# A change to a kernel

A Trainium2 kernel in Tile. Each change is traced through the code before it is run; then its result is given, and at the end why.

## The inputs

From the reference program:

~~~python
D_MODEL = 1024
BATCH = 1
SEQ = 512
DEPTH = 2
GRID_W = 64
CTX_LEN = 256
EPS = 1e-6
CONV_DIM = 512
CONV_K = 31
MLSTM_HEADS = 4
MLSTM_DIM = 1024
MLSTM_HEAD_DIM = MLSTM_DIM // MLSTM_HEADS
MLSTM_CHUNK = 64
M_INIT = -1e30
ATTN_HEADS = 8
ATTN_KV_HEADS = 2
ATTN_GROUP = ATTN_HEADS // ATTN_KV_HEADS
ATTN_HEAD_DIM = 64
ATTN_DIM = ATTN_HEADS * ATTN_HEAD_DIM
KV_DIM = ATTN_KV_HEADS * ATTN_HEAD_DIM
Q_BLOCK = 128
ROPE_THETA = 10000.0
D_FF = 2816
FFN_CONV_K = 3
N_BRANCH = 3
IN_SIZES = (2 * CONV_DIM, 3 * MLSTM_DIM, MLSTM_DIM, 4 * MLSTM_HEADS, ATTN_DIM, KV_DIM, KV_DIM, N_BRANCH * D_MODEL)
N_IN = sum(IN_SIZES)
kernel_name = "hybrid_conv_mlstm_gqa_prefix_dit_block"
_drawn_inputs = setup_inputs
def setup_inputs(seed: int = 0) -> dict:
    key = jax.random.key(seed)
    ks = jax.random.split(key, 32)
    f32 = jnp.float32
    D = D_MODEL
    L = DEPTH
    def nrm(i, shape, scale):
        return jax.random.normal(ks[i], shape, f32) * scale
    fb = jnp.linspace(3.0, 6.0, MLSTM_HEADS, dtype=f32)
    zh = jnp.zeros((MLSTM_HEADS,), f32)
    gate_base = jnp.concatenate([zh, fb, zh, fb])
    return {
        "x": nrm(0, (BATCH, SEQ, D), 1.0),
        "c": nrm(1, (BATCH, D), 1.0),
        "ctx": nrm(2, (BATCH, CTX_LEN, D), 1.0),
        "c_ctx": nrm(3, (D,), 1.0),
        "ada_w": nrm(4, (L, D, 6 * D), 0.5 * D ** -0.5),
        "ada_b": nrm(5, (L, 6 * D), 0.02),
        "norm1_w": 1.0 + nrm(6, (L, D), 0.02),
        "norm2_w": 1.0 + nrm(7, (L, D), 0.02),
        "w_in": nrm(8, (L, D, N_IN), D ** -0.5),
        "branch_gate_b": nrm(9, (L, N_BRANCH * D), 0.02),
        "conv_dw_w": nrm(10, (L, CONV_K, CONV_DIM), CONV_K ** -0.5),
        "conv_dw_b": nrm(11, (L, CONV_DIM), 0.02),
        "conv_ln_w": 1.0 + nrm(12, (L, CONV_DIM), 0.02),
        "conv_ln_b": nrm(13, (L, CONV_DIM), 0.02),
        "w_conv_out": nrm(14, (L, CONV_DIM, D), CONV_DIM ** -0.5),
        "mlstm_gate_b": gate_base + nrm(15, (L, 4 * MLSTM_HEADS), 0.1),
        "mlstm_norm_w": 1.0 + nrm(16, (L, MLSTM_DIM), 0.02),
        "w_mlstm_out": nrm(17, (L, MLSTM_DIM, D), MLSTM_DIM ** -0.5),
        "q_norm_w": 1.0 + nrm(18, (L, ATTN_HEAD_DIM), 0.02),
        "k_norm_w": 1.0 + nrm(19, (L, ATTN_HEAD_DIM), 0.02),
        "w_attn_out": nrm(20, (L, ATTN_DIM, D), ATTN_DIM ** -0.5),
        "w_out": nrm(21, (L, D, D), D ** -0.5),
        "ffn_w_up": nrm(22, (L, D, 2 * D_FF), D ** -0.5),
        "ffn_conv_w": nrm(23, (L, FFN_CONV_K, 2 * D_FF), FFN_CONV_K ** -0.5),
        "ffn_conv_b": nrm(24, (L, 2 * D_FF), 0.02),
        "ffn_w_down": nrm(25, (L, D_FF, D), D_FF ** -0.5),
    }
def setup_inputs(seed=0):
    import zlib
    import numpy as np
    out = dict(_drawn_inputs(seed))
    spreads = {}
    factors = {'norm1_w': 7.08,
     'norm2_w': 6.32,
     'branch_gate_b': 8.0,
     'conv_dw_b': 8.0,
     'conv_ln_w': 8.0,
     'conv_ln_b': 8.0,
     'mlstm_norm_w': 8.0,
     'q_norm_w': 8.0,
     'k_norm_w': 8.0,
     'ffn_conv_b': 6.809}
    for name, (base, spread) in spreads.items():
        noise = np.random.default_rng([zlib.crc32(name.encode()), seed]).standard_normal(out[name].shape)
        drawn = base * np.exp(spread * noise) if base else spread * noise
        out[name] = jnp.asarray(drawn.astype(out[name].dtype))
    for name, factor in factors.items():
        out[name] = (out[name] * factor).astype(out[name].dtype)
    return out
~~~

## The kernel

This version passes the check below. Parts that the changes do not touch are left out, as marked.

~~~python
from collections import deque
from contextlib import ExitStack
import numpy as np
import concourse.bass as bass
import concourse.tile as tile
from concourse import mybir
F32 = mybir.dt.float32
F32R = mybir.dt.float32r
AF = mybir.ActivationFunctionType
ALU = mybir.AluOpType
AX = mybir.AxisListType
PSUM = bass.MemoryType.PSUM
DRAM = bass.MemoryType.DRAM
D = 1024
KC = D // 128
L = 512
C = 256
T = L + C
# ... lines 19 to 25 left out
AH = 8
DFF = 2816
NF = DFF // 128
GRID_W = 64
GP = HALF + L + HALF + C + HALF
CW = L + HALF + C
XO, CO = HALF, HALF + L + HALF
NEG = -1e30
O_CONV, O_Q, O_K, O_V, O_O = 0, 1024, 2048, 3072, 4096
O_G, O_AQ, O_AK, O_AV, O_BG = 5120, 5136, 5648, 5776, 5904
UNIT = 4
BLOCKS = (1400, 1368)
# ... lines 38 to 51 stand in the diff
ENGINES = {mybir.EngineType.PE, mybir.EngineType.DVE, mybir.EngineType.Activation, mybir.EngineType.Pool,
           mybir.EngineType.SP}
def span(a, n=128):
    return tuple(range(a, a + n))
def ffn_order(opt):
    out, waiting, i = [], None, 0
    groups = opt["fgroups"]
    for g, n in enumerate(groups):
        for j in range(n):
            if g < len(groups) - 1 and j == min(opt["skew"], n - 1) and waiting:
# ... lines 62 to 66 left out
        waiting = ("down", i, n)
        i += n
    return out + [waiting]
PARS = dict(n1=(0, 8), adab=(8, 48), n2=(56, 8), cb=(64, 4), gb=(68, 1), qw=(69, 1), kw=(70, 1), fw0=(71, 66), fb0=(137, 22),
# ... lines 71 to 152 left out
class Weights:
# ... lines 154 to 158 left out
    def load(self, upto):
        while self.loaded < min(upto, self.units):
            u = self.loaded
            self.raws[u] = self.more(u) if self.shared and u % 2 else \
                self.pool.tile([128, UNIT * 128], F32, tag="raw", bufs=RAW, name=f"raw{self.l}_{u}")
# ... lines 164 to 167 left out
    def split(self, upto):
        if self.next and upto > self.units:
            self.next.split(upto - self.units)
        for u in range(len(self.parts), min(upto, self.units)):
            self.load(u + 1)
            raw = self.raws.pop(u)
            hi = self.pool.tile([128, UNIT * 128], F32R, tag="wh", name=f"wh{self.l}_{u}")
            lo = self.pool.tile([128, UNIT * 128], F32R, tag="wl", name=f"wl{self.l}_{u}")
            self.nc.scalar.activation(out=hi, in_=raw, func=AF.Copy)
            eng = self.nc.vector if self.shared and u % 2 else self.nc.gpsimd
            eng.tensor_tensor(out=lo, in0=raw, in1=hi.bitcast(F32), op=ALU.subtract)
            self.parts[u] = hi, lo
    def take(self, *specs):
        u, j = divmod(len(self.blocks), UNIT)
        if j == 0:
            self.split(u + 1)
        if j <= 1 < j + len(specs):
            self.split(u + SPLITS + 1)
# ... lines 186 to 190 left out
class Filler:
    def __init__(self, each=None):
        self.queue, self.late, self.each = deque(), [], each
    def add(self, *works):
        self.queue.extend(works)
    def chain(self, work):
        n = next(work, None)
        if n is not None:
            self.late.append([n, work])
    def tick(self):
# ... lines 201 to 205 left out
        for w in due:
            self.late.remove(w)
            self.chain(w[1])
# ... lines 209 to 218 left out
    def run(self, n):
        for _ in range(n):
            self.step()
# ... lines 222 to 225 left out
    def drain(self, left=0):
        while self.trim() and len(self.queue) > left:
            self.step()
# ... lines 229 to 231 left out
def build(tc, A):
    nc = tc.nc
    pe, dve, act, pool, sp = nc.tensor, nc.vector, nc.scalar, nc.gpsimd, nc.sync
    plans = []
    with ExitStack() as es:
# ... lines 237 to 239 left out
        wp = es.enter_context(tc.tile_pool(name="wp", bufs=3))
        tp = es.enter_context(tc.tile_pool(name="tp", bufs=1))
        dp = es.enter_context(tc.tile_pool(name="dp", bufs=1, space=DRAM))
        pp = es.enter_context(tc.tile_pool(name="pp", bufs=2, space=PSUM))
        uid = [0]
        def nm(s):
            uid[0] += 1
            return f"{s}_{uid[0]}"
        def alloc(tag, bufs, w, dt=F32):
            return tp.tile([128, w], dt, tag=tag, name=nm(tag), bufs=bufs)
        def big():
            return xp.tile([128, T], F32, tag="big", name=nm("big"))
        def t3(w=T):
            return alloc("t3", 3, w)
        def sg2():
            return alloc("sig", 2, T)
        def tb(dt=F32, w=T):
            return alloc("B", 8, w, dt)
        def tcc(dt=F32, w=T):
            return alloc("C", CB, w, dt)
        def tac(w, dt=F32):
# ... lines 261 to 268 stand in the diff
            return pp.tile([128, w], F32, tag="pv", name=nm("pv"))
        def copy(out, in_):
            act.activation(out=out, in_=in_, func=AF.Copy)
        def gated(out, v, t):
            dve.scalar_tensor_tensor(out=out, in0=t, scalar=1.0, in1=v, op0=ALU.add, op1=ALU.mult)
        def lo_part(out, src, hi, eng=None):
            (eng or dve).tensor_tensor(out=out, in0=src, in1=hi.bitcast(F32), op=ALU.subtract)
        cc = cp.tile([128, KC, 2], F32, name="cc")
        sp.dma_start(out=cc, in_=A["cc"])
        cst = cp.tile([128, NSEL + 16], F32, name="cst")
        sp.dma_start(out=cst, in_=A["cst"])
# ... lines 280 to 284 left out
        for l in range(DEPTH):
            p_ = cp.tile([128, NPRE], F32, name=f"pre{l}")
            sp.dma_start(out=p_, in_=A["par"][l, :, 0:NPRE])
# ... lines 288 to 297 left out
        dve.tensor_tensor(out=cs[:, :, 0:2], in0=csg, in1=cc, op=ALU.mult)
        eps = cp.tile([128, 1], F32, name="eps")
        dve.memset(eps, EPS)
        def layer_pars(l):
            p_ = tp.tile([128, NPAR - NPRE], F32, tag="par", name=nm("par"), bufs=1)
            sp.dma_start(out=p_, in_=A["par"][l, :, NPRE:NPAR])
            pars.append(p_)
            a_ = p_[:, NHALF - NPRE:]
            pool.tensor_scalar(out=a_, in0=a_, scalar1=0.5, scalar2=None, op0=ALU.mult)
# ... lines 307 to 312 left out
        def ada_load(l, vec, k, j):
            r = ada_room(l)[:, 0:512]
            sp.dma_start(out=r, in_=A["aw"][l, vec, k, :, 512 * j:512 * j + 512])
# ... lines 316 to 342 left out
        def ada_first():
# ... lines 344 to 348 left out
            def load(f, vec):
                rs = []
                for k in range(KC):
                    rs.append(next(room)(w=512))
                    sp.dma_start(out=rs[k], in_=A["aw"][0, vec, k, :, 512 * f:512 * f + 512])
# ... lines 354 to 376 left out
        def ada_dve(l, vec, streams=2):
            accs = [[alloc("P", PB, 512) for _ in range(2)] for _ in range(streams)]
# ... lines 379 to 381 left out
            for i, (k, j) in enumerate(order):
                r_, ahead = ahead, ada_load(l, vec, *order[i + 1]) if i + 1 < len(order) else None
                for q in range(streams):
                    a_ = accs[q][j]
                    if k == 0:
                        dve.tensor_scalar(out=a_, in0=r_, scalar1=cs[:, k, q:q + 1], scalar2=None, op0=ALU.mult)
                    else:
                        dve.scalar_tensor_tensor(out=a_, in0=r_, scalar=cs[:, k, q:q + 1], in1=a_, op0=ALU.mult, op1=ALU.add)
# ... lines 390 to 399 left out
        def background(n=1):
            for _ in range(n):
                while pending:
# ... lines 403 to 405 left out
                    except StopIteration:
                        pending.pop(0)
# ... lines 408 to 413 left out
            ps = sm()
            for i, s_ in enumerate(src):
                pe.matmul(ps[:, 0:n], one.to_broadcast([128, 128]), s_[:, a:a + n], start=(i == 0),
                          stop=(i == len(src) - 1))
            return ps
        def spread(src, w, row=0):
            r = sm()
            for g in range(4):
                pe.matmul(r[:, g * w:g * w + w], ident[:, 32 * g + row:32 * g + row + 1].to_broadcast([128, 128]), src[:, 0:w],
                          start=True, stop=True)
            return r
        def send_rows(out, src, w, row=0):
            for g in range(4):
                sp.dma_start(out=out[:, g * w:g * w + w],
                             in_=src[32 * g + row:32 * g + row + 1, 0:w].rearrange("p (o n) -> p o n", o=1).to_broadcast([1, 128, w]))
        def row_sums(srcs, a, w):
            ps = sm()
            for i, s_ in enumerate(srcs):
                for g in range(4):
                    pe.matmul(ps[32 * g:32 * g + 32, 0:w], one.to_broadcast([128, 32]), s_[:, a + g * w:a + g * w + w],
                              start=(i == 0), stop=(i == len(srcs) - 1), tile_position=(0, 32 * g))
            return ps
        def rsqrt(out, sums, scale):
            act.activation(out=out, in_=sums, func=AF.Sqrt, scale=scale, bias=eps)
            dve.reciprocal(out, out)
        def rstd(srcs, a, n, cnt):
            w = n // 4
# ... lines 441 to 460 left out
        class Norm:
            def __init__(self, l, nw, sc0, sh0, opt):
                self.opt = opt
# ... lines 464 to 479 left out
            def scale_early(self, xs, seg):
                o, n, s = seg
                r = rstd([self.acc, self.last[seg]], o, n, D)[:, 0:n]
                for k in range(KC):
                    dve.tensor_tensor(out=xs[k][:, o:o + n], in0=xs[k][:, o:o + n], in1=r, op=ALU.mult)
            def factors(self, k0=0, n=KC):
                if self.amul is None:
                    self.amul = tp.tile([128, KC, 2], F32, tag="amul", name=nm("amul"), bufs=2)
                for q in range(2):
                    dve.scalar_tensor_tensor(out=self.amul[:, k0:k0 + n, q], in0=mods[self.l][:, self.sc0 + k0:self.sc0 + k0 + n, q],
                                             scalar=1.0, in1=par(self.l, self.nw, k0, n), op0=ALU.add, op1=ALU.mult)
# ... lines 491 to 497 left out
            def raw_block(self, xs, seg, k, r=None):
                o, n, s = seg
                y = t3()[:, o:o + n]
                if r is not None:
                    dve.tensor_tensor(out=y, in0=xs[k][:, o:o + n], in1=r[:, 0:n], op=ALU.mult)
# ... lines 503 to 505 left out
            def block_parts(self, y, seg, k):
# ... lines 507 to 509 left out
                lo_part(hl[:, o:o + n], y, hh[:, o:o + n], dve if k in self.opt["dve_lo"] else pool)
# ... lines 511 to 517 left out
            def apply(self, xs, seg, n, each):
# ... lines 519 to 522 left out
                rsqrt(y, ps[:, 0:w], 1.0 / D)
                yield n
                r = spread(y, w)
                y = self.raw_block(xs, seg, 0, r)
                for k in range(KC):
                    yield each
                    y, y0 = self.raw_block(xs, seg, k + 1, r) if k < KC - 1 else None, y
                    self.block_parts(y0, seg, k)
        def accumulate(ps, w, h, k, n_k, sts, segs=None):
            for o, n, s in sts:
                so = o if segs is None else segs[s]
                for i, (w_, h_) in enumerate(((0, 0), (0, 1), (1, 0))):
# ... lines 535 to 541 stand in the diff
                    done(ps)
                yield
        def w_in(cols):
            return [("w_in", k * 128, cols) for k in range(KC)]
        def split(src, w, make, eng=None):
            hi, lo = make(), make()
            copy(hi[:, 0:w], src)
            lo_part(lo[:, 0:w], src, hi[:, 0:w], eng)
            return hi, lo
        xscr = dp.tile([KC, 128, T], F32, name="xscr")
        xs = []
        for k in range(KC):
            t = big()
            sp.dma_start(out=t, in_=A["xt"][k])
            xs.append(t)
        norm = Norm(0, "n1", 8, 0, OPT[0])
        more = lambda u: alloc("P", PB, UNIT * 128)
        W = Weights(nc, A["ws"], 0, wp, more)
        first = ada_first()
        next(first)
# ... lines 562 to 565 left out
        for f in range(2):
            next(first)
# ... lines 568 to 570 left out
        fill = Filler()
        for l in range(DEPTH):
            opt = OPT[l]
            on = lambda name: dict(a=act, d=dve, p=pool)[opt[name]]
# ... lines 575 to 605 left out
            emt = tp.tile([128, T // 256, 128], F32, tag="emt", name=nm("emt"))
# ... lines 607 to 612 left out
            def mgates(gp):
# ... lines 614 to 623 left out
                li, z, e, u, ln, lf, ms, g = [tcc() for _ in range(8)]
# ... lines 625 to 627 left out
                act.activation(out=e[R, :], in_=z[R, :], func=AF.Abs)
# ... lines 629 to 632 left out
                pool.memset(emt, 1.0)
# ... lines 634 to 640 left out
                dve.tensor_tensor(out=e[R, :], in0=e[R, :], in1=u[R, :], op=ALU.mult)
# ... lines 642 to 650 left out
                dve.tensor_tensor_scan(out=g[R, :], data0=rm[R, :], data1=lf[R, :], initial=0.0, op0=ALU.mult, op1=ALU.add)
# ... lines 652 to 669 left out
                dve.tensor_tensor(out=csx[R], in0=css[R].rearrange("p (o n) -> p o n", o=1).to_broadcast([36, 8, 15]),
                                  in1=selrow[R].rearrange("p (n o) -> p n o", o=1).to_broadcast([36, 8, 15]), op=ALU.mult)
                yield 3
                for P_, nat, sc in dirs:
                    dve.tensor_scalar(out=em[P_, nat], in0=ms[P_, sc], scalar1=-88.0, scalar2=-1.0, op0=ALU.max,
                                      op1=ALU.mult)
                yield 2
                for dr in range(2):
                    for i in range(2):
                        g_ = 32 * (2 * dr + i)
                        act.activation(out=emt[g_:g_ + NH], func=AF.Exp,
# ... lines 681 to 705 left out
            def qk_part(h, i):
                w, sts = (tq, own) if i < 2 else (T, both)
                def done(ps):
                    qk_of.setdefault(h, []).append(split(ps[:, 0:w], w, lambda: tb(F32R)))
                return proj(w_in(span((O_Q, O_K)[i // 2] + h * HD + i % 2 * 128)), hs, sts, done)
            def v_proj(h):
                va, vb = mm(), sm()
# ... lines 713 to 739 left out
            def conv_in(i, pa, pg):
# ... lines 741 to 747 left out
                for o, n, s in own:
                    go = XO if s == 0 else CO
                    dve.scalar_tensor_tensor(out=t[:, go:go + n], in0=sg[:, o:o + n], scalar=1.0, in1=pa[:, o:o + n],
                                             op0=ALU.add, op1=ALU.mult)
                a = tac(cw)
                w0 = TAPS * i
                def tap(j):
                    if j == 0:
                        dve.tensor_scalar(out=a, in0=t[:, 0:cw], scalar1=par(l, "cw", w0), scalar2=par(l, "cb", i),
                                          op0=ALU.mult, op1=ALU.add)
                        return
                    dve.scalar_tensor_tensor(out=a, in0=t[:, j:j + cw], scalar=par(l, "cw", w0 + j), in1=a, op0=ALU.mult,
                                             op1=ALU.add)
                taps.extend([lambda j=j: tap(j) for j in range(TAPS)])
# ... lines 762 to 770 left out
            gates = iter(opt["gates"])
            def bgate():
                g = next(gates)
                def done(ps):
                    t = sg2()
                    act.activation(out=t[:, 0:tq], in_=ps[:, 0:tq], func=AF.Tanh, scale=0.5,
                                   bias=par(l, "bg", g[0] * 8 + g[1]))
                    sgs[g] = t
                return proj(w_in(span(O_BG + g[0] * D + g[1] * 128)), hs, own, done)
            rope = []
            def qk_norm(ps, sts, nw, t):
                w = sum(n for _, n, _ in sts)
# ... lines 783 to 786 left out
                for o, n, s in sts:
                    half_sums(sq, o, n)
                yield 4
                for o, n, s in sts:
                    r = half_spread(sq, o, n)
                    dve.tensor_tensor(out=t[:, o:o + n], in0=t[:, o:o + n], in1=r, op=ALU.mult)
# ... lines 793 to 796 left out
                for a in range(4):
                    b = a ^ 1
                    dve.tensor_tensor(out=u[32 * a:32 * a + 32, 0:L], in0=t[32 * b:32 * b + 32, 0:L],
                                      in1=rope[1][32 * b:32 * b + 32, :], op=ALU.mult)
                dve.tensor_tensor(out=t[:, 0:L], in0=t[:, 0:L], in1=rope[0], op=ALU.mult)
                dve.tensor_tensor(out=t[:, 0:L], in0=t[:, 0:L], in1=u[:, 0:L], op=ALU.add)
            ocs = {}
            def chunk(c_):
                def done(ps):
                    ocs[c_] = tgl(T) if c_ < 2 else tb() if c_ == 2 else alloc("rs", 2, T)
                    fill.chain(qk_norm(ps, own, par(l, "qw"), ocs[c_]))
                return proj(w_in(span(O_AQ + c_ * 64, 64) + span(O_AQ + (c_ + 4) * 64, 64)), hs, own, done)
            groups = ([(4, 1)] if wc else []) + [(0, 0), (2, 0)]
            def decay(h, grp, pieces):
                b0, s = grp
                qs = slice(b0 * 128, b0 * 128 + 256)
# ... lines 813 to 816 left out
                yield opt["rows_gap"]
                if s == 0:
                    full = [2, 3] if b0 == 0 else [0, 1]
                    for c_ in range(2):
                        t = tcc()
                        pieces.append((4 + c_, t, 0, 0, 512, 0))
                        pieces.append((full[c_], t, 512, 256 if b0 == 0 else 0, 256, 512))
                t = tcc()
                pieces.append((b0, t, 0, 0, 384, 0))
                pieces.append((b0 + 1, t, 384, 128, 384, 512))
                for masked in (False, True):
                    if masked:
# ... lines 829 to 832 left out
                        yield opt["mask_gap"]
                    for key, t, off, a0, w, _ in pieces:
                        for x in range(w // 128):
                            c0 = a0 + x * 128
                            dr, qb = c0 // 256, b0 + (c0 % 256) // 128
# ... lines 838 to 840 left out
            def scores(grp, q, k, pieces, pair):
                b0, s = grp
                qs = slice(b0 * 128, b0 * 128 + 256)
                ps = sm()
                for n_, (key, t, off, a0, w, _) in enumerate(pieces[2 * pair:2 * pair + 2]):
# ... lines 846 to 852 left out
                for n_, (key, t, off, a0, w, _) in enumerate(pieces[2 * pair:2 * pair + 2]):
                    sc = ps[:, n_ * 256:n_ * 256 + 256]
                    if w == 512:
                        v_ = t[:, off:off + 512].rearrange("p (a n) -> p a n", a=2)
                        dve.scalar_tensor_tensor(out=v_, in0=sc.rearrange("p (o n) -> p o n", o=1).to_broadcast([128, 2, 256]),
                                                 scalar=1.0 / 16, in1=v_, op0=ALU.mult, op1=ALU.mult)
                        continue
                    x = a0
                    while x < a0 + w:
                        n = min(a0 + w, (x // 256 + 1) * 256) - x
                        dst = t[:, off + x - a0:off + x - a0 + n]
                        dve.scalar_tensor_tensor(out=dst, in0=sc[:, x % 256:x % 256 + n], scalar=1.0 / 16, in1=dst,
                                                 op0=ALU.mult, op1=ALU.mult)
                        x += n
            def denominators(grp, pieces):
                acc = alloc("den", 1, 512)
                add = lambda out, a, b: dve.tensor_tensor(out=out, in0=a, in1=b, op=ALU.add)
                if grp[1] == 0:
                    (_, t0, *_), (_, t1, *_) = pieces[0], pieces[2]
                    add(acc, t0[:, 0:512], t1[:, 0:512])
                    for key, t, off, a0, w, _ in (pieces[1], pieces[3], pieces[4], pieces[5]):
                        add(acc[:, a0:a0 + w], acc[:, a0:a0 + w], t[:, off:off + w])
                else:
                    t = pieces[0][1]
                    dve.tensor_copy(acc[:, 0:128], t[:, 0:128])
                    dve.tensor_copy(acc[:, 384:512], t[:, 384 + 256:768])
                    add(acc[:, 128:384], t[:, 128:384], t[:, 384:640])
                return acc
            def normalise(h, i, pieces, acc):
                b0 = groups[i][0]
                parts[h, i] = []
                dps = row_sums([acc], 0, 128)
                dn = alloc("rd", 2, 128)
                act.activation(out=dn, in_=dps[:, 0:128], func=AF.Abs)
                dve.tensor_tensor(out=dn, in0=dn, in1=emt[:, b0 // 2, :], op=ALU.max)
                dve.reciprocal(dn, dn)
                send_rows(acc, dn, 128, h)
                yield opt["norm_gap"]
                for key, t, off, a0, w, mo in pieces:
                    dve.tensor_tensor(out=t[:, off:off + w], in0=t[:, off:off + w], in1=acc[:, a0:a0 + w], op=ALU.mult)
                    if w == 512:
                        pool.tensor_tensor(out=t[:, 0:256], in0=t[:, 0:256], in1=t[:, 256:512], op=ALU.add)
                    elif w == 384:
                        a_, b_ = t[:, off:off + 128], t[:, off + 256:off + 384]
                        pool.tensor_tensor(out=a_ if mo == 0 else b_, in0=a_, in1=b_, op=ALU.add)
                    parts[h, i].append([key, t[:, mo:mo + 256]])
                yield 2
                weight_parts(parts[h, i][:PB])
            def weight_parts(some):
# ... lines 902 to 904 left out
                for _, src, p_ in some:
                    lo_part(p_[:, 256:512], src, p_[:, 0:256])
            def apply_v(ps, parts, ki, v):
                vh, vl = v
                key, _, p_ = parts[ki]
# ... lines 910 to 923 left out
            def head_apply(h, ht, o, n, r):
                for dd in range(2):
                    dve.scalar_tensor_tensor(out=ht[dd][:, o:o + n], in0=ht[dd][:, o:o + n], scalar=par(l, "mnw", 2 * h + dd),
                                             in1=r, op0=ALU.mult, op1=ALU.mult)
                    gated(ht[dd][:, o:o + n], ht[dd][:, o:o + n], sigs[h, dd][:, o:o + n])
            def head_norm(h, ht):
                sq = head_squares(ht, 0, tq)
                yield 4
                w = tq // 4
                ps = row_sums([sq[0]], 0, w)
                y = sq[0][:, 0:w]
                rsqrt(y, ps[:, 0:w], 1.0 / HD)
                r = sq[1][:, 0:tq]
                send_rows(r, y, w)
                yield opt["norm_gap"]
                head_apply(h, ht, 0, tq, r)
            def group_norm(h, ht, o, n):
                sq = head_squares(ht, o, n)
                yield 2
                w = n // 4
                ps = row_sums([sq[0]], o, w)
                y = sq[0][:, o:o + w]
                rsqrt(y, ps[:, 0:w], 1.0 / HD)
                yield 3
                head_apply(h, ht, o, n, spread(y, w)[:, 0:n])
                normed.append(o)
# ... lines 950 to 959 left out
            def head_step(h, what, i):
                at = h, i
                if what == "D":
                    pieces[at] = []
                    yield from decay(h, groups[i], pieces[at])
                elif what == "S":
                    q, k = qk_of[h][0:2], qk_of[h][2:4]
                    for pair in range(len(pieces[at]) // 2):
                        scores(groups[i], q, k, pieces[at], pair)
                        if pair < len(pieces[at]) // 2 - 1:
                            yield opt["score_gap"]
                    accs[at] = denominators(groups[i], pieces[at])
                elif what == "R":
                    yield from normalise(h, i, pieces.pop(at), accs.pop(at))
                elif what == "V":
                    ps, ps_parts = pv(), parts.pop(at)
# ... lines 976 to 981 left out
                    if h not in hts:
                        hts[h] = [big(), big()]
                        og.extend(hts[h])
# ... lines 985 to 987 left out
                    if h == NH - 1:
                        fill.chain(group_norm(h, hts[h], o, 256))
                    elif i == len(groups) - 1:
                        fill.chain(head_norm(h, hts[h]))
                elif what == "s":
# ... lines 993 to 995 left out
            def head(h):
                adds, steps = opt["heads"][h]
                for what in adds.split():
                    if what == "c":
                        fill.add(conv(h))
                    elif what[0] == "o":
                        fill.add(o_gate(h, int(what[1])))
                    elif what[0] == "x":
                        fill.add(chunk(int(what[1])))
                    elif what == "b":
                        fill.add(bgate())
                    elif what == "q":
                        fill.add(*[qk_part(h + 1, i) for i in range(4)])
                    elif what == "v":
                        fill.add(v_proj(h + 1))
                pos = 0
                for step in steps.split():
                    at, what = step.split(":")
                    fill.run(int(at) - pos)
                    pos = int(at)
                    if what == "D*":
                        for i in range(opt["early"]):
                            fill.chain(head_step(h + 1, "D", i))
                    else:
                        fill.chain(head_step(h, what[0], int(what[1:] or 0)))
            for what in opt["first"].split():
                if what == "g":
                    fill.add(proj(w_in(tuple(gate)), hs, both, lambda ps: fill.chain(mgates(ps))))
                elif what in "qQK":
                    fill.add(*[qk_part(0, i) for i in dict(q=range(4), Q=(0, 1), K=(2, 3))[what]])
                elif what == "v":
                    fill.add(v_proj(0))
            if l:
                fill.run(3)
                fill.chain(norm.apply(xs, segs[1], 7, 1))
            fill.drain(1)
            fill.settle()
            for i in range(opt["early"]):
                fill.chain(head_step(0, "D", i))
            fill.drain()
            for h in range(NH):
                head(h)
                fill.drain()
            mg = {}
            def mlstm_out(m):
                def done(ps):
                    mg[m] = big()
                    gated(mg[m][:, 0:tq], ps[:, 0:tq], sgs[1, m][:, 0:tq])
                return proj([("w_mlstm_out", k * 128, span(m * 128)) for k in range(KC)], (ogs[k] for k in range(KC)), own, done)
            csegs = [(o, 0 if s == 0 else L + HALF, n) for o, n, s in own]
            def conv_norm():
# ... lines 1047 to 1054 left out
                for o, a, n in csegs:
                    mps = ones_sum([s01], o, n)
                    for i in range(4):
                        dve.scalar_tensor_tensor(out=cacc[i][:, a:a + n], in0=mps[:, 0:n], scalar=-1.0 / CONV,
                                                 in1=cacc[i][:, a:a + n], op0=ALU.mult, op1=ALU.add)
                    for i in range(4):
                        t = q01 if i == 0 else t3()
                        act.activation(out=t[:, o:o + n], in_=cacc[i][:, a:a + n], func=AF.Square)
                        if i:
                            dve.tensor_tensor(out=q01[:, o:o + n], in0=q01[:, o:o + n], in1=t[:, o:o + n], op=ALU.add)
                yield 12
                for o, a, n in csegs:
                    w = n // 4
                    ps = row_sums([q01], o, w)
                    rsqrt(q01[:, o:o + w], ps[:, 0:w], 1.0 / CONV)
                yield 4
                for o, a, n in csegs:
# ... lines 1072 to 1088 stand in the diff
            def key_parts():
                yield from qk_norm(mx_.pop("kp"), both, par(l, "kw"), kn)
                yield 2
                for v_ in range(2):
                    own_, oth = slice(64 * v_, 64 * v_ + 64), slice(64 - 64 * v_, 128 - 64 * v_)
                    a = tb(F32R)
                    copy(a[own_, :], kn[own_, :])
                    b = tb(F32R)
                    dve.tensor_copy(b[own_, :], kn[own_, :])
                    lo_part(a[oth, :], kn[own_, :], a[own_, :])
                    o0 = 64 - 64 * v_
                    pool.memset(b[oth, :].bitcast(F32), 0.0)
                    pool.memset(b[o0:o0 + 4, :].bitcast(F32), 1.0)
# ... lines 1102 to 1104 left out
            def keys():
                def done(ps):
                    mx_["kp"] = ps
                    fill.chain(key_parts())
                return proj(w_in(span(O_AK)), hs, both, done)
            def values():
                def done(ps):
                    copy(av[:, 0:T], ps[:, 0:T])
                    vt.extend([tb(F32R).rearrange("p (b n) -> p b n", n=192) for _ in range(3)])
# ... lines 1114 to 1116 left out
                    fill.chain(transposed())
# ... lines 1118 to 1137 left out
                    on("add").tensor_tensor(out=mg[m][:, 0:tq], in0=mg[m][:, 0:tq], in1=t[:, 0:tq], op=ALU.add)
                specs = [(matrix, c if branch == 2 else c * 128, span(m * 128)) for c in range(4)]
                return proj(specs, src, own, done)
            heads, ready = {}, set()
            def prepare(i):
                v_, qn = i % 2, ocs[i // 2]
                own_, oth = slice(64 * v_, 64 * v_ + 64), slice(64 - 64 * v_, 128 - 64 * v_)
                o0 = 64 - 64 * v_
                q1, q2 = tcc(F32R), tcc(F32R)
                copy(q1[own_, 0:tq], qn[own_, 0:tq])
                copy(q1[oth, 0:tq], qn[own_, 0:tq])
                pool.memset(q2[oth, 0:tq].bitcast(F32), 0.0)
                lo_part(q2[own_, 0:tq], qn[own_, 0:tq], q1[own_, 0:tq])
                heads[i] = q1, q2
                mx = tp.tile([128, 8], F32, tag="mx", name=nm("mx"), bufs=2)
                mc = tp.tile([128, 8], F32, tag="mc", name=nm("mc"), bufs=2)
                yield 3
                for o, n, s in own:
                    q0, nb = o // 128, n // 128
                    if s == 0:
                        for qb in range(q0, q0 + nb):
                            ps = pv()
                            pe.matmul(ps, q1[:, qb * 128:qb * 128 + 128], ks_[v_][:, 0:L], start=True, stop=True)
                            dve.reduce_max(out=mx[:, qb:qb + 1], in_=ps, axis=AX.X)
                            yield opt["prep"]
                    m_ = mc if s == 0 else mx
                    for qb in range(q0, q0 + nb, 2):
                        ps = pv()
                        for j in range(2):
                            pe.matmul(ps[:, j * C:j * C + C], q1[:, (qb + j) * 128:(qb + j) * 128 + 128], ks_[v_][:, L:T],
                                      start=(j == 0), stop=True, skip_group_check=True)
                        dve.reduce_max(out=m_[:, qb:qb + 2], in_=ps.rearrange("p (j n) -> p j n", j=2), axis=AX.X)
                        if qb + 2 < q0 + nb:
                            yield opt["prep"]
                    if s == 0:
                        dve.tensor_tensor(out=mx[:, q0:q0 + nb], in0=mx[:, q0:q0 + nb], in1=mc[:, q0:q0 + nb], op=ALU.max)
                    yield 2
                    rp = pv()[0:nb, 0:128]
                    pe.matmul(rp, mx[:, q0:q0 + nb], ident, start=True, stop=True)
                    dve.scalar_tensor_tensor(
                        out=q2[o0:o0 + nb, o:o + n].rearrange("p (i n) -> p i n", i=nb),
                        in0=rp.rearrange("p (o n) -> p o n", o=1).to_broadcast([nb, nb, 128]), scalar=-1.0,
                        in1=ident[0:nb, 0:nb].rearrange("p (i o) -> p i o", o=1).to_broadcast([nb, nb, 128]),
                        op0=ALU.mult, op1=ALU.mult)
                    if s == 0 and wc:
                        yield 2
                ready.add(i)
            ys = []
            def conv_parts():
                for i in range(4):
                    sg, zz = tcc(), tcc()
                    for o, a, n in csegs:
                        src = cacc[i][:, a:a + n]
                        act.activation(out=sg[:, o:o + n], in_=src, func=AF.Tanh, scale=par(l, "lnw", i), bias=par(l, "lnb", i))
                        dve.tensor_scalar(out=zz[:, o:o + n], in0=src, scalar1=par(l, "lnw", i), scalar2=par(l, "lnb", i),
                                          op0=ALU.mult, op1=ALU.add)
                    yield 2
                    gated(zz[:, 0:tq], zz[:, 0:tq], sg[:, 0:tq])
                    yield 1
                    ys.append((tac(T, F32R), tcc(F32R)))
                    copy(ys[i][0][:, 0:tq], zz[:, 0:tq])
                    yield 1
                    lo_part(ys[i][1][:, 0:tq], zz[:, 0:tq], ys[i][0][:, 0:tq], on("ylo"))
                    yield 2
            kn, av = t3(), t3()
            fill.add(keys(), values(), bgate(), *[chunk(i) for i in (1, 2, 3)])
            fill.run(16)
            fill.chain(conv_parts())
            fill.run(8)
            fill.chain(prepare(0))
            fill.drain()
            for m in range(KC):
                fill.add(branch_out(m, "w_conv_out", ys, 0), bgate())
            fill.add(bgate())
            items = []
            for i in range(AH):
                for o, n, s in own:
                    kb = list(range(NB)) if s == 0 else [4, 5]
                    items += [(i, o, n, b, ki, ki == len(kb) - 1) for ki, b in enumerate(kb)]
            ps_, ops = {}, {}
            def attend(j):
                i, qo, n_q, b, ki, _ = items[j]
                assert i in ready
                v_, (q1, q2) = i % 2, heads[i]
                ksl = slice(b * 128, b * 128 + 128)
                ps = sm()
                pe.matmul(ps[:, 0:n_q], ks_[v_][:, ksl], q1[:, qo:qo + n_q], start=True, stop=False)
                pe.matmul(ps[:, 0:n_q], kr[v_][:, ksl], q2[:, qo:qo + n_q], start=False, stop=True)
                ph, pl = alloc("P", PB, 512, F32R), alloc("P", PB, 512, F32R)
                if ki in opt["exp2"]:
# ... lines 1228 to 1230 left out
                if ki not in opt["exp2"]:
                    dve.tensor_copy(ph[:, 0:n_q], p_[:, 0:n_q])
                lo_part(pl[:, 0:n_q], p_[:, 0:n_q], ph[:, 0:n_q], pool if ki in opt["lo_pool"] else dve)
                ps_[j] = ph, pl
            def weigh(j):
# ... lines 1236 to 1238 left out
                ph, pl = ps_.pop(j)
                if ki == 0:
                    ops[0] = pv()
                o_ = ops[0]
                for x, (a_, b_) in enumerate(((0, ph), (0, pl), (1, ph))):
                    pe.matmul(o_[:, 0:n_q], vblock(b, a_)[:, 64 * v_:64 * v_ + 128], b_[:, 0:n_q],
                              start=(ki == 0 and x == 0), stop=(last and x == 2))
                if last:
                    rc, w = alloc("den", 1, 512), n_q // 2
                    for x, to in enumerate((oth, own_)):
                        copy(rc[to, 0:w], o_[oth, x * w:x * w + w])
                    dve.reciprocal(rc[:, 0:w], rc[:, 0:w])
                    for x, at in enumerate((oth, own_)):
                        dve.tensor_tensor(out=oc[own_, qo + x * w:qo + x * w + w], in0=o_[own_, x * w:x * w + w],
                                          in1=rc[at, 0:w], op=ALU.mult)
            LEAD, todo = 2, KC * 12
            for j in range(LEAD):
                attend(j)
            for j, it in enumerate(items):
                if j == 0 or it[0] != items[j - 1][0]:
                    if it[0] + 1 < AH:
                        fill.chain(prepare(it[0] + 1))
                fill.run((j + 1) * todo // len(items) - j * todo // len(items))
                weigh(j)
                fill.tick()
                if j + LEAD < len(items):
                    attend(j + LEAD)
                    fill.tick()
            ao = []
            for c_ in range(4):
                hi, lo = tac(T, F32R), tcc(F32R)
                copy(hi[:, 0:tq], ocs[c_][:, 0:tq])
                lo_part(lo[:, 0:tq], ocs[c_][:, 0:tq], hi[:, 0:tq])
                ao.append((hi, lo))
            fill.drain()
            ms_ = []
            for m in range(KC):
                fill.add(branch_out(m, "w_attn_out", ao, 2))
                if m + 2 < KC:
                    fill.add(bgate())
                fill.drain()
# ... lines 1280 to 1284 left out
            for m in range(KC):
                t = big()
                sp.dma_start(out=t[:, 0:tq], in_=(A["xt"] if l == 0 else xscr)[m][:, 0:tq])
                xs.append(t)
            segs = [X, XC] if wc else [XA, XB]
            norm = Norm(l, "n2", 32, 24, opt)
            def residual(ps, m, seg, gain, po=None):
                o, n, s = seg
                po = o if po is None else po
                dve.scalar_tensor_tensor(out=xs[m][:, o:o + n], in0=ps[:, po:po + n], scalar=gain[:, m, s:s + 1],
                                         in1=xs[m][:, o:o + n], op0=ALU.mult, op1=ALU.add)
            halved = tp.tile([128, KC, 2], F32, tag="amul", name=nm("halved"), bufs=2)
            dve.tensor_scalar(out=halved, in0=mods[l][:, 16:24, :], scalar1=0.5, scalar2=None, op0=ALU.mult)
# ... lines 1298 to 1308 left out
            fill.drain()
            W.shared = True
            fill.add(*[merged(m, segs[1]) for m in range(KC)])
            fill.run(6)
            fill.chain(norm.apply(xs, segs[0], 10, 5))
            fill.drain()
# ... lines 1315 to 1326 left out
            def conv3(i, half, ps):
# ... lines 1328 to 1330 left out
                for o, n, s in own:
                    dve.scalar_tensor_tensor(out=t[:, o + 1:o + n], in0=ps[:, o:o + n - 1], scalar=fw(0),
                                             in1=t[:, o + 1:o + n], op0=ALU.mult, op1=ALU.add)
                    dve.scalar_tensor_tensor(out=t[:, o:o + n - 1], in0=ps[:, o + 1:o + n], scalar=fw(2),
                                             in1=t[:, o:o + n - 1], op0=ALU.mult, op1=ALU.add)
                return t
            def up_end(i, ua, ps):
# ... lines 1338 to 1343 left out
                dve.tensor_tensor(out=sg[:, 0:tq], in0=sg[:, 0:tq], in1=ua[:, 0:tq], op=ALU.mult)
# ... lines 1345 to 1349 left out
            def up(i):
                u = []
                yield from proj(up_cols(i, 0), hs, own, lambda ps: u.append(conv3(i, 0, ps)))
                yield from proj(up_cols(i, 1), hs, own, lambda ps: fill.chain(up_end(i, u[0], ps)))
            def up_first():
                pss = [mm(), mm()]
# ... lines 1356 to 1360 left out
                fill.chain(up_end(0, conv3(0, 0, pss[0]), pss[1]))
            def down(m, ug, sts, done):
                n_g = len(ug)
                return proj([("ffn_w_down", i * 128, span(m * 128)) for i in ug], (us[i] for i in ug), sts, done)
            gain2 = mods[l][:, 40:48, :]
            fill.add(up_first())
            fill.run(3)
            fill.chain(norm.apply(xs, segs[1], 5, 1))
            for kind, i0, n_g in ffn_order(opt):
                if kind == "up":
                    if i0:
                        fill.add(up(i0))
                    fill.drain()
# ... lines 1374 to 1376 left out
                if i0 + n_g < NF:
                    for m in range(KC):
                        fill.add(down(m, ug, own, lambda ps, m=m: [residual(ps, m, seg, gain2) for seg in own]))
                    fill.drain()
# ... lines 1381 to 1383 left out
                if l == DEPTH - 1:
                    def out(ps, m):
                        residual(ps, m, X, gain2)
                        sp.dma_start(out=A["out"][m], in_=xs[m][:, 0:L])
                    fill.add(*[down(m, ug, own, lambda ps, m=m: out(ps, m)) for m in range(KC)])
                    fill.drain()
                else:
                    norm = Norm(l + 1, "n1", 8, 0, OPT[l + 1])
                    def out(ps, m, seg):
                        residual(ps, m, seg, gain2)
                        norm.square(m, xs[m], seg)
                        sp.dma_start(out=xscr[m][:, seg[0]:seg[0] + seg[1]], in_=xs[m][:, seg[0]:seg[0] + seg[1]])
                    for seg in segs:
                        W.shared = seg == segs[1]
                        fill.add(*[down(m, ug, [seg], lambda ps, m=m, seg=seg: out(ps, m, seg)) for m in range(KC)])
                        if seg == segs[1]:
                            fill.run(4)
                            fill.chain(norm.apply(xs, segs[0], 8, 3))
                        fill.drain()
# ... lines 1403 to 1405 left out
def kernel(**inputs):
# ... lines 1407 to 1418 left out
    return np.ascontiguousarray(got.reshape(D, L).T).reshape(1, L, D)
~~~

## The check

Each version is built for the chip and then run in the instruction-level simulator with its race detector on. The run must end, and the outputs must be finite and agree with the reference within bounds. A version can fail by a data race, a semaphore race, a deadlock, NaN or inf, wrong values, a read of memory that it has not written, or a refusal by the build. The simulator fills memory that was never written with NaN and refuses most reads of bytes that still belong to an earlier tile. Tile gives a tile its slot at its first write; tiles of one tag take their slots in the order in which the code first writes them, while other ready work may be reordered; a deadlock over slots is found when the kernel is built. The race detector takes semaphore waits and drains, with what follows from them, as order. Queue order serves between TensorE's matmuls and transposes, except in the row-tile case below; on another engine it does not order a compute instruction's write after an earlier compute instruction's read, whatever the distance. It also counts as data races, when nothing orders them, two engines on one PSUM bank and 32-partition quadrant, reads included; two matmuls from different row tiles of one tiling mode into one bank and quadrant; and two Pool instructions in which different Q7 cores both read or both write the same 16 partitions, the cores being counted from each operand's start partition. A wait on an engine's compute instruction covers its earlier compute instructions. Most reads of SBUF or PSUM bytes last written under another tensor's name are refused, padding included.

## Change 1, to the kernel above

~~~diff
--- before.py
+++ after.py
@@ -38,14 +38,13 @@
 HEADS = [["c o0 o1 q v", "0:D1 2:S0 6:R0 9:S1 18:D2 22:V0 24:R1 26:S2 41:R2 44:V1 60:V2 60:D*"]] * 3 +     [["c o0 o1 b b x0", "0:D1 2:S0 6:R0 9:S1 18:D2 24:R1 26:S2 28:V0 40:R2 44:V1 52:s 56:V2"]]
 HEADS1 = [["c o0 o1 q v", "2:S0 13:D1 17:R0 23:S1 39:R1 40:V0 60:D* 62:V1"]] * 3 +     [["c o0 o1 b b x0", "2:S0 13:D1 17:R0 23:S1 39:R1 40:V0 53:s 56:V1"]]
 COMMON = dict(
-    outs="b 2 b 3 b 4 b 5 b 6 b 7",
     gates=[(branch, m) for branch in (1, 0, 2) for m in range(KC)],
     score_gap=5, rows_gap=4, mask_gap=2, prep=2)
-OPT = [dict(COMMON, heads=HEADS, early=1, norm_gap=10, first="g q v",
+OPT = [dict(COMMON, partial=2, heads=HEADS, early=1, norm_gap=10, first="g q v",
             fgroups=[4, 4, 4, 4, 2, 4], skew=2,
             exp2=(0, 1, 2, 3, 4, 5), lo_pool=(0, 1, 2, 5),
             ylo="p", add="d", dve_lo=(0, 2, 4, 6)),
-       dict(COMMON, heads=HEADS1, early=1, norm_gap=14, first="Q g K v",
+       dict(COMMON, partial=4, heads=HEADS1, early=1, norm_gap=14, first="Q g K v",
             fgroups=[4, 3, 4, 4, 3, 4], skew=1,
             exp2=(0, 1, 2), lo_pool=(2, 5),
             ylo="d", add="p", dve_lo=(0, 1, 3, 5, 6, 7))]
@@ -261,8 +260,15 @@
             return alloc("AC", 4, w, dt)
         def tgl(w, dt=F32):
             return alloc("G", 2, w, dt)
+        halves = []
         def mm():
+            halves.clear()
             return pp.tile([128, 1024], F32, tag="mm", name=nm("mm"))
+        def mm_half():
+            if not halves:
+                t = mm()
+                halves.extend([t[:, 512:1024], t[:, 0:512]])
+            return halves.pop()
         def sm(w=512):
             return pp.tile([128, w], F32, tag="sm", name=nm("sm"))
         def pv(w=512):
@@ -535,7 +541,7 @@
                     pe.matmul(ps[:, o:o + n], w[w_], h[h_][:, so:so + n], start=(k == 0 and i == 0 and o % 512 == 0),
                               stop=(k == n_k - 1 and i == 2), skip_group_check=True)
         def proj(specs, hs, sts, done, segs=None):
-            ps = mm()
+            ps = mm() if max(o + n for o, n, _ in sts) > 512 else mm_half()
             for k, (spec, h) in enumerate(zip(specs, hs, strict=True)):
                 accumulate(ps, W.take(spec), h, k, len(specs), sts, segs)
                 if k == len(specs) - 1:
@@ -1072,17 +1078,17 @@
                     r_ = spread(q01[:, o:o + n // 4], n // 4)
                     for i in range(4):
                         dve.tensor_tensor(out=cacc[i][:, a:a + n], in0=cacc[i][:, a:a + n], in1=r_[:, 0:n], op=ALU.mult)
-            og_ = [mlstm_out(0), mlstm_out(1)]
+            og_ = [mlstm_out(m) for m in range(opt["partial"])]
             for g_ in og_:
                 for _ in range(6):
                     next(g_)
                     fill.tick()
             fill.settle()
-            fill.add(*og_)
+            fill.add(*og_[:2])
             fill.run(4)
             fill.chain(conv_norm())
-            for what in opt["outs"].split():
-                fill.add(bgate() if what == "b" else mlstm_out(int(what)))
+            for m in range(2, KC):
+                fill.add(bgate(), og_[m] if m < len(og_) else mlstm_out(m))
             fill.drain()
             background_all()
             ks_, kr, vt = [], [], []
~~~

### Trace

1. The hunks in order.
 - OPT: `outs` goes. `partial=2` for layer 0 and `partial=4` for layer 1 arrive.
 - `halves`, `mm()`, `mm_half()`: PSUM tag "mm" (2 slots of 4 KiB, two banks each). One tile may serve two projections, columns 0:512 then 512:1024.
 - `proj`: a full tile if some `o + n` exceeds 512, else a half.
 - Output projections: `opt["partial"]` of them run six of eight blocks, the first two are finished, and the rest are queued behind gates. Tags touched by order: wh, wl, raw, sig, big.

2. PSUM space. mm takes 2 x 2 banks, sm 2 and pv 2, which is 8 banks. The tile shape stays `[128, 1024]`, so nothing grows.

3. Do the halves share a bank? Columns 0:512 of fp32 are 2048 bytes, one bank, and 512:1024 are the next. The Trainium skill's PSUM page says that `first_mm` clears the bits of the whole 2 KiB bank it writes, and only of that bank. `start=(k == 0 and i == 0 and o % 512 == 0)` uses the o inside the half, so o=0 gives one start in each half's own bank. A start in the upper half leaves an open sum in the lower half intact. ACT or DVE may read one half while TensorE writes the other, because the banks differ.

4. Widths. In layer 0 `own` reaches T=768, so those projections take `mm()`. A segment such as XC (512, 256) gives 768 and also a full tile, so `ps[:, 512:768]` exists. In layer 1 `own` ends at 512. The consumers `ps[:, 0:tq]`, `conv3`'s `ps[:, o + 1:o + n]` and `residual`'s `ps[:, po:po + n]` stay inside 512. Keys, values, `mgates` and K parts use `both` and get 768. `merged`'s body is left out. Its `segs` and `po` machinery permits an offset of 0, and nothing printed reads past a half.

5. Are results read by late work safe? `qk_norm(ps, ...)` and `up_end(i, u[0], ps)` read `ps` inside `done`, before their first `yield`. Each half is a view of its tile, so the tile is released only after every access of both halves. Sequential projections X, Y in tile 1 and Z, V in tile 2 mean that the next tile waits for X and Y. That is no stricter than two full tiles. `halves.clear()` in `mm()` drops an unused half, so a later full tile never finds an old half reopened.

6. The generators. `proj` takes its PSUM at its first `next`, and matmuls follow at once. Six `next` calls run k=0..5. `zip` draws `ogs[0]` to `ogs[5]`, which is heads 0 to 2. `ogs[6]` and `ogs[7]` come from head 3 through `group_norm`, and `fill.settle()` runs before k=6. The two further partial projections draw the same six.

7. Gates. Head 3 adds two `bgate()`, giving sgs[1,0] and sgs[1,1]. The new loop for m=2..7 is `bgate(), og_[m]` or `bgate(), mlstm_out(m)`. That equals the old "b 2 b 3 ... b 7". `sgs[1, m]` exists before `gated` reads it, and the two "sig" slots are consumed in the old order. `mg[m] = big()` still happens at `done`, also in order. Layer 0 has `len(og_)` = 2, so its emission is the old one.

8. If `halves` is empty when layer 1 starts `og_`: og_0 and og_1 take tile A, og_2 and og_3 take B. The gate for m=2 opens a tile after A's two sums are finished, and a later gate opens one after B's are. But is it empty?

9. Run head 3 of layer 1: "c o0 o1 b b x0". The last K part before it calls `mm()`, as `v_proj` does, so the list is empty. The conv uses pa and pg (its driver is left out), either two halves or full tiles. o0 and o1 make two and the gates two more. x0 pops the lower half of a tile P, so P's upper half remains. The printed `group_norm` uses `sm()` only and does not clear it. Step 8's assumption therefore fails.

10. The corrected layout: og_0 in P upper, og_1 in Q lower, og_2 in Q upper, og_3 in a new tile R lower. R needs P's slot, and P holds og_0, whose k=6,7 are emitted after og_3's first matmul. Is this a cycle?

11. Which things does og_0's tail need? Its bank already holds its own partial sum. It needs `ogs[6]` and `ogs[7]`, produced from work that does not read R. It also needs weights. Count blocks from the start s of og_0, a multiple of 4 if every earlier projection took 8 (`v_proj`'s body is left out). og_0 takes 0..5, og_1 6..11, og_2 12..17, og_3 18..23, and the tails of og_0 and og_1 take 24..27. With UNIT=4 the tails are in unit 6. `wp` has 3 slots, so unit 6 needs unit 3 released, which is blocks 12..15, all og_2's. og_2 lives in Q and is not blocked. Unit 5 needs unit 2 (blocks 8..11, og_1), also free. Weights for og_0's tail can be made while og_3 has not begun.

12. So the tail depends on nothing of R. Tile fixes the order of first writes inside a tag, while other ready work may be reordered. The tail matmuls write a tile that already has its slot, and so may go ahead of og_3's first write. Then `gated(mg[0]...)` reads P using sgs[1,0], x0's `qk_norm` has read the lower half, P is released and R gets the slot. The graph has no cycle. It would be one only if emission order alone bound TensorE.

13. After that, the gate for m=2 takes R upper. The gate for m=3 opens S in Q's slot after og_1 and og_2 are done. The gate for m=4 takes S upper. `mlstm_out(4)` opens a tile in R's slot after og_3 and the m=2 gate. Unit 7 needs unit 4 (og_2, og_3), reachable once R has its slot.

14. FFN: `up_first` takes two full tiles, and `up` then takes halves. Each pair of halves is read before the second tile after it. No operand changes engine or memory, and no hand-written wait is removed.

15. Weighing. No race, stale read or wrong flag follows from the halves. The riskiest access is og_3's first matmul into a third mm tile while og_0 is open. What closes it is the free unit 6 from `wp` with `bufs=3`, which lets og_0's tail go first. The remaining risk is a slot deadlock at build if the tail cannot pass og_3. The forecast is a pass.

Verdict before the run: it passes the check (chance of passing: 69 in 100).

### Result

The version deadlocked.

~~~text
DeadlockException: Deadlock detected!
Tile wh1_95_20140 (needed by I-20142, InstActivation from kernel.py::175) is waiting for a slot of tag 'wh' of pool 'wp' (bufs=3); all of that tag's slots are held by wh1_92_20085, wh1_93_20103, wh1_94_20121.
Tile mm_1892_20128 (needed by I-20129, InstMatmult from kernel.py::541) is waiting for a slot of tag 'mm' of pool 'pp' (bufs=2); all of that tag's slots are held by mm_1855_19846, mm_1886_20056.
Tile raw1_98_20150 (needed by I-20151, InstDMACopy from kernel.py::163) is waiting for a slot of tag 'raw' of pool 'wp' (bufs=3); all of that tag's slots are held by raw1_95_20095, raw1_96_20113, raw1_97_20132.
If the tiles on a line above must be live at the same time, raise bufs= for their tag or give some of them another tag.
  line 1420, in kernel: with tile.TileContext(nc, schedule_with_timeline_sim=True) as tc:
~~~

## Trying a fix

Step 10 found this wait: `mm_1892` is og_3's tile, `mm_1855` and `mm_1886` are P and Q; wh and raw queue behind it. Step 12's escape by reordering failed. `og_` must start on a fresh pair, so that its four open sums fill two tiles.

~~~diff
--- before.py
+++ after.py
@@ -1079,4 +1079,5 @@
                     for i in range(4):
                         dve.tensor_tensor(out=cacc[i][:, a:a + n], in0=cacc[i][:, a:a + n], in1=r_[:, 0:n], op=ALU.mult)
+            halves.clear()
             og_ = [mlstm_out(m) for m in range(opt["partial"])]
             for g_ in og_:
~~~

With `halves` empty, og_0 and og_1 share one tile, og_2 and og_3 the other. The second takes the slot of x0, whose readers come earlier. Gate m=2 opens a tile after og_0 and og_1 end, gate m=4 after og_2 and og_3. PSUM still totals 8 banks, and later halves pair evenly. The risk is a fault in the left-out users of halves that this deadlock hid. A pass is likely. Chance of passing: 85 in 100.

The patched version passed the check.

The run confirms that opening the four sums on a fresh pair cures the deadlock; on a chip it was not run. `partial=4` and the halves remain; x0's spare half goes unused. "later halves pair evenly" is wrong beyond this stage: the takes printed from `fill.add(keys(), values(), bgate(), ...)` through the `w_attn_out` loop come to 4 + 17 + 14 = 35, an odd count that this run accepted.

## Why change 1 failed

The rule comes from the message: a slot is reused only when its holder is released, and here neither holder was. A half counts as its whole tile. Likely the tails, or the `group_norm` work behind `ogs[6]` and `ogs[7]`, never passed the blocked instructions; the message does not say which. That `mm_1892` is og_3's tile and that its two holders are P and Q is counted from the code, partly over bodies that are left out (`conv`, `o_gate`, `v_proj`). The patch bears it out, since its one line changes only how the halves pair. Before the change, `mlstm_out(0)` and `mlstm_out(1)` opened one full tile each, two for two slots.

On a chip. The build stops while the instructions are being ordered, so no program exists and nothing reaches a chip.

The trace in hindsight. Step 12 went wrong: "The tail matmuls write a tile that already has its slot, and so may go ahead of og_3's first write." The kernel is built inside `tc.manual_schedule(engines=ENGINES)`, where TensorE issues its instructions in the written order, so the tails were not permitted to pass og_3's first matmul, and the cycle is there. Also unchecked was whether `group_norm`, which supplies `ogs[6]` and `ogs[7]` through `row_sums` and `spread` and may be partly emitted by the later `fill.settle()`, would get past.

Steps 9 and 10 had the right layout. Step 5's "no stricter than two full tiles" looked only at projections run one after another; with partial sums, a tile keeps its slot until both halves finish.

Step 8's layout, with `halves` empty, was sound: the patched version makes it true and passes. Step 15 named this deadlock as the residual risk but ranked it below a pass. Its claim that the free unit 6 closes the access because it "lets og_0's tail go first" is false as well: free weight slots do not make the scheduler run the tail.

To carry over. When a change leaves more accumulations open across the slots of one PSUM tag, list in emission order which tile holds each one, including any half left over from before. Under `manual_schedule`, treat a first write that needs a slot freed only by later-emitted work on its engine as a likely deadlock, and do not count on reordering to save it.
